# A change to a kernel

A Trainium2 kernel in Tile. Each change is traced through the code before it is run; then its result is given, and at the end why.

## The inputs

From the reference program:

~~~python
D_MODEL = 1024
BATCH = 1
SEQ = 256
DEPTH = 1
HEAD_DIM = 64
SCALE = HEAD_DIM ** -0.5
EPS = 1e-6
NEG = -1e30
DIL_PAIRS = ((128, 1), (512, 4), (2048, 16))
N_DIL_GROUPS = len(DIL_PAIRS)
HEADS_A = 8
WIDTH_A = N_DIL_GROUPS * HEADS_A * HEAD_DIM
OUT_A = HEADS_A * HEAD_DIM
ROT_DIM_A = HEAD_DIM // 4
THETA_PARTIAL = 500000.0
HEADS_B_Q = 8
HEADS_B_KV = 2
WIDTH_B_Q = HEADS_B_Q * HEAD_DIM
WIDTH_B_KV = HEADS_B_KV * HEAD_DIM
OUT_B = WIDTH_B_Q
Q_BLOCK = 128
GRID_W = 64
THETA_AXIAL = 10000.0
N_BRANCHES = 2
IN_COLS = 3 * WIDTH_A + WIDTH_B_Q + 2 * WIDTH_B_KV + N_BRANCHES * D_MODEL
N_EXPERTS = 32
TOP_K = 4
D_FF = 1024
SWIGLU_LIMIT = 7.0
SWIGLU_ALPHA = 1.702
EXPERT_BLOCK = 128
DEPTH_2 = 2
N_MIXERS = 3
GDN_DK = 128
GDN_DV = 128
GDN_HEADS = D_MODEL // GDN_DK
GDN_CONV = 4
GDN_CHUNK = 64
GDN_QK = GDN_HEADS * GDN_DK
GDN_V = GDN_HEADS * GDN_DV
GDN_IN = 2 * GDN_QK + 2 * GDN_V + 2 * GDN_HEADS
MOBA_DH = 128
MOBA_HEADS = D_MODEL // MOBA_DH
MOBA_BLOCK = 256
def setup_inputs(seed=0):
    out = dict(first_inputs(seed))
    for name, value in second_inputs(seed + 1).items():
        if name != "x":
            out[name + "_2"] = value
    return out
def setup_inputs(seed=0):
    import zlib
    import numpy as np
    out = dict(_drawn_inputs(seed))
    spreads = {}
    factors = {'qn_a': 3.053,
     'kn_a': 5.092,
     'qn_b': 3.459,
     'b_gate_up': 4.705,
     'b_down': 5.343,
     'a_norm_g_2': 22.807}
    for name, (base, spread) in spreads.items():
        noise = np.random.default_rng([zlib.crc32(name.encode()), seed]).standard_normal(out[name].shape)
        drawn = base * np.exp(spread * noise) if base else spread * noise
        out[name] = jnp.asarray(drawn.astype(out[name].dtype))
    for name, factor in factors.items():
        out[name] = (out[name] * factor).astype(out[name].dtype)
    return out
~~~

## The kernel

This version passes the check below. Parts that the changes do not touch are left out, as marked.

~~~python
import math
from contextlib import ExitStack
import numpy as np
import concourse.bass as bass
import concourse.tile as tile
from concourse import mybir
from concourse.bass import ds
from concourse._compat import with_exitstack
F32 = mybir.dt.float32
F32R = mybir.dt.float32r
I32 = mybir.dt.int32
U32 = mybir.dt.uint32
AF = mybir.ActivationFunctionType
OP = mybir.AluOpType
AX = mybir.AxisListType
D = 1024
S = 256
# ... lines 18 to 26 stand in the diff
BIAS = 9
TAIL = 5
MANUAL = {mybir.EngineType.PE, mybir.EngineType.DVE, mybir.EngineType.Activation}
ALL = MANUAL | {mybir.EngineType.Activation, mybir.EngineType.Pool}
# ... lines 31 to 36 left out
A = 8
# ... lines 38 to 47 left out
def dense_tiles():
    first, second = [], []
    def cols(plan, w, c0, n=512, nk=8):
# ... lines 51 to 55 left out
    for br, w in enumerate(("w_proj_a", "w_proj_b")):
# ... lines 57 to 80 left out
    return first, second
def bcast(ap, n):
    return bass.AP(tensor=ap.tensor, offset=ap.offset, ap=[[0, n]] + [list(x) for x in ap.ap])
class Ring:
# ... lines 85 to 91 stand in the diff
        v = self._view(place, shape)
        for n, (dst, src) in enumerate(parts):
            self.nc.sync.dma_start(dst(v), src)
            if n in between:
# ... lines 96 to 113 stand in the diff
        return v
    def free(self, i=None):
# ... lines 116 to 145 stand in the diff
        gens = [g for g in gens if next(g, 0) is None]
@with_exitstack
def kernel_body(ctx: ExitStack, tc: tile.TileContext, a, out):
    nc = tc.nc
    P = nc.NUM_PARTITIONS
    cst = ctx.enter_context(tc.tile_pool(name="cst", bufs=1))
    ringp = ctx.enter_context(tc.tile_pool(name="ringp", bufs=1))
    psum = ctx.enter_context(tc.tile_pool(name="psum", bufs=2, space=bass.MemoryType.PSUM))
    def mm_tiles(n=2):
        return [psum.tile([128, 512], F32, name="mm", bufs=4) for _ in range(n)]
    plan = []
    same = lambda v: v
    first, second = dense_tiles()
    def plan_dense(w, tiles):
        at = 0
        for i, parts in enumerate(tiles):
# ... lines 162 to 164 left out
            if w is a["w_first"] and i == 0:
                plan.append(((nk, n), [(lambda v, k=k: v[:, k:k + 2], src[:, k:k + 2]) for k in range(0, nk, 2)]))
            else:
                plan.append(((nk, n), [(same, src)]))
    plan_dense(a["w_first"], first)
    n_block1 = len(plan)
    both = {}
    for e in range(NE + 1):
        if e < NE:
            for k in range(4):
                w = a["w_gate_up"][e, k // 2]
# ... lines 176 to 182 stand in the diff
        f = {NE - 2: 0, NE - 1: NE - 4, NE: NE - 2}.get(e, 0 if e % 2 else e - 2)
        if e and f >= 0 and (f or e == 2):
            w2 = lambda f, n: a["w_down"][f // 2, n][:, f % 2 * TILE:(f % 2 + 1) * TILE].rearrange("p (k c) -> p k c", k=8)
            for n in range(2):
                if n and e == NE:
                    for k0, ks in ((0, (0, 4)), (4, (4, 6, 8))):
                        plan.append(((8, 512), [(lambda v, o=4 * h + k - k0, m=k1 - k: v[:, o:o + m], w2(f + h, 1)[:, k:k1])
                                                for k, k1 in zip(ks, ks[1:]) for h in range(2)]))
                else:
                    both[len(plan)] = a["w_down"][f // 2, n]
                    for h in range(2):
                        plan.append(((8, 512), [(same, w2(f + h, n))]))
    n_moe = len(plan)
    plan_dense(a["w_second"], second)
    def const(name, shape, src, eng=nc.scalar):
        t = cst.tile(shape, F32, name=name)
        eng.dma_start(t, src)
        return t
# ... lines 201 to 214 stand in the diff
    sp1 = b1.enter_context(ExitStack())
# ... lines 216 to 230 stand in the diff
    nc.sync.dma_start(xp[0], a["xp"][:128, :])
# ... lines 232 to 240 stand in the diff
            nc.tensor.matmul(idle[:, :128], x, x, start=True, stop=True)
    def late(pool, shape, name, src):
        t = pool.tile(shape, F32, name=name, bufs=1)
        nc.sync.dma_start(t, src)
        return t
    def rsqrt(dst, src, scale, eps):
        n = dst.shape[-1]
# ... lines 248 to 251 left out
    class Halves:
        def __init__(self, n_tiles, unit, first=0):
# ... lines 254 to 286 left out
    def dense_tok(ps, xh, xl, hv, nk, n, unit, head=1, tail=1, hooks={}, mid=None):
        nu = nk // unit
        cuts = sorted({0, nu} | set(range(min(head, nu), max(nu - tail, 0) + 1)))
        for u0, u1 in zip(cuts, cuts[1:]):
            ws = [hv.get() for _ in range(u0, u1)]
            for t in range(2):
                for k in range(u0 * unit, u1 * unit):
                    wh, wl = ws[k // unit - u0]
                    u = k % unit
                    if mid and t and u1 == nu and u == 0:
                        mid(k // unit - u0)
                    hs = xh[:, k, t * 128:(t + 1) * 128]
                    ls = xl[:, k, t * 128:(t + 1) * 128]
                    o = ps[t][:, :n]
                    nc.tensor.matmul(o, hs, wh[:, u], start=k == 0, stop=False)
                    nc.tensor.matmul(o, hs, wl[:, u], start=False, stop=False)
                    nc.tensor.matmul(o, ls, wh[:, u], start=False, stop=k == nk - 1)
            for u in range(u0, u1):
                if u in hooks:
                    hooks[u]()
    def transposed(dst_fn, src, nd, evac):
        for k in range(0, nd, 2):
            pt = psum.tile([128, 2, 256], F32, name="tp")
# ... lines 310 to 314 left out
    def halves_T(dst_h, dst_l, src, t, n):
        pt = psum.tile([128, 4, 128], F32, name="tp")
        for k in range(4):
            nc.tensor.transpose(pt[:, k], src[:, (4 * n + k) * 128:(4 * n + k + 1) * 128], ident)
        v = lambda x: x[:, 4 * n:4 * n + 4, t * 128:(t + 1) * 128]
        nc.scalar.activation(v(dst_h), pt, AF.Copy)
        yield
        nc.vector.tensor_tensor(v(dst_l), pt, v(f32(dst_h)), op=OP.subtract)
    def drain(gen):
        for _ in gen:
            pass
    hT_h = rt.tile([128, 8, S], F32R)
    hT_l = rt.tile([128, 8, S], F32R)
    start = ctx.enter_context(ExitStack())
    start.enter_context(tc.manual_schedule(engines=ALL))
# ... lines 330 to 344 left out
    hv = Halves(1, 2, 2)
    hv.ahead = -1
# ... lines 347 to 378 left out
    products(0, 3, ("hh", "lh", "hl"))
    for u in (1, 2, 3):
        products(1, u, ("hh", "lh", "hl"))
    start.close()
    start = ctx.enter_context(ExitStack())
    start.enter_context(tc.manual_schedule(engines={mybir.EngineType.Pool}))
    gqk_b = att.tile([128, 2, 64], F32, bufs=1)
    nc.sync.dma_start(gqk_b[:, 0], bcast(a["qn_b"], 128))
    nc.sync.dma_start(gqk_b[:, 1], bcast(a["kn_b"], 128))
    rope_b = late(att, [128, 2, 2, 64], "rope_b", a["c_rope_b"].rearrange("(t p) (c d) -> p t c d", p=128, c=2))
    gqk_a = att.tile([128, 2, 3, 64], F32, bufs=1)
    nc.sync.dma_start(gqk_a[:, 0], bcast(a["qn_a"], 128))
    nc.sync.dma_start(gqk_a[:, 1], bcast(a["kn_a"], 128))
# ... lines 392 to 399 stand in the diff
    start.close()
    def head_factors(sqt, nh):
        s_ = wk.tile([128, 24], F32, name="ss")
        r_ = wk.tile([128, 24], F32, name="rs")
        for t in range(2):
            c = slice(t * nh, (t + 1) * nh)
            nc.vector.tensor_reduce(s_[:, c], sqt[:, t, :nh * 64].rearrange("p (h d) -> p h d", d=64),
                                    axis=AX.X, op=OP.add)
            rsqrt(r_[:, c], s_[:, c], 1.0 / 64, 1e-6)
# ... lines 409 to 433 left out
            pt = psum.tile([128, 2, 256], F32, name="tp")
# ... lines 435 to 465 left out
            pt = psum.tile([128, 2, 256], F32, name="tp")
# ... lines 467 to 473 left out
    def att_a(hp):
        q, k, v = QA[hp], KA[hp], VA[hp]
        Pm, PT = {}, {}
        def scores(h, t):
            sc = psum.tile([128, 512], F32, name="sc")
# ... lines 479 to 493 left out
        def flip(h):
            pt = att.tile([128, 8, 128], F32, name="pt")
            for half in range(2):
                tp = psum.tile([128, 4, 128], F32, name="tp")
# ... lines 498 to 523 left out
        o = psum.tile([128, 256], F32, name="sc")
# ... lines 525 to 528 left out
    def att_b(b):
        Pm, PT = {}, {}
        def scores(x):
            sc = psum.tile([128, 2, 256], F32, name="sc")
# ... lines 533 to 546 left out
        def flip(x):
            tp = psum.tile([128, 2, 256], F32, name="tp")
# ... lines 549 to 558 left out
        o = psum.tile([128, 256], F32, name="sc")
# ... lines 560 to 573 left out
    ps = mm_tiles()
    dense_tok(ps, hT_h, hT_l, Halves(1, 4), 8, 256, 4, hooks={0: rest[H1]})
# ... lines 576 to 580 left out
    hv = Halves(12, 2)
    for hp in range(4):
# ... lines 583 to 585 left out
        for g in range(3):
            ps = mm_tiles()
            dense_tok(ps, hT_h, hT_l, hv, 8, 384, 2, hooks=rest)
# ... lines 589 to 591 left out
            else:
                for t in range(2):
                    nc.scalar.activation(VA[hp][:, t].rearrange("p g c -> p (g c)"), ps[t][:, :384], AF.Copy)
        att_b(hp)
        att_a(hp)
    sp1.close()
    split = sp1.enter_context(tc.tile_pool(name="split1b", bufs=3, reuse_waits="tile"))
    depth = 2
# ... lines 600 to 612 stand in the diff
    def gates(br):
        hv = Halves(2, 2)
        gb = wk.tile([128, D], F32, name="gb", bufs=1)
# ... lines 616 to 622 stand in the diff
                nc.scalar.activation(sig[c][:, t], sig[c][:, t], AF.Sigmoid)
    def branch(br, oh, ol):
# ... lines 625 to 631 stand in the diff
                    nc.vector.tensor_tensor(m, ps[t], g, op=OP.mult)
                else:
                    nc.vector.tensor_tensor(g, ps[t], g, op=OP.mult)
                    nc.vector.tensor_tensor(m, m, g, op=OP.add)
    gates(0)
    branch(0, oA_h, oA_l)
    gates(1)
    branch(1, oB_h, oB_l)
    mT_h, mT_l = hT_h, hT_l
    def evac_m(k, pt):
        for kk in range(2):
            nat = pt[:, kk].rearrange("p (r j i) -> p i j r", r=4, j=4)
            v = lambda t: t[:, k + kk].rearrange("p (i j r) -> p i j r", j=4, r=4)
            nc.scalar.activation(v(mT_h), nat, AF.Copy)
            nc.vector.tensor_tensor(v(mT_l), nat, v(f32(mT_h)), op=OP.subtract)
    transposed(None, merged, 8, evac_m)
# ... lines 648 to 665 stand in the diff
    h2 = rt.tile([128, 2, D], F32, name="hT_h")
    def x1_sum(t, c, y):
        s_ = slice(c * 512, (c + 1) * 512)
        nc.vector.tensor_tensor(acc[:, t, s_], y, xn[t][:, s_], op=OP.add)
        nc.scalar.activation(scratch, acc[:, t, s_], AF.Square, accum_out=ssm[:, t, c:c + 1])
        nc.vector.tensor_tensor(xn[t][:, s_], acc[:, t, s_], g_ffn_row[:, s_], op=OP.mult)
        if c:
            nc.gpsimd.tensor_tensor(ssm[:, t, 0:1], ssm[:, t, 0:1], ssm[:, t, 1:2], op=OP.add)
            rsqrt(rsm[:, t:t + 1], ssm[:, t, 0:1], 1.0 / D, 1e-6)
    def x1_T(t, c):
        pt = psum.tile([128, 4, 128], F32, name="tp")
# ... lines 677 to 695 left out
        for _ in range(n):
            nc.tensor.matmul(idle[:, :128], ident, ident, start=True, stop=True)
    hv = Halves(2, 2)
    ps = mm_tiles()
# ... lines 700 to 705 left out
    ps = mm_tiles()
# ... lines 707 to 711 left out
    rkp = psum.tile([128, 2, NE], F32, name="sc")
    with tc.manual_schedule(engines=ALL):
        dense_tok(ps, mT_h, mT_l, hv, 8, 512, 2, tail=3, mid=first_half)
# ... lines 715 to 723 left out
        nc.tensor.matmul(rkp[:, 0], ltri, sel[:, 0], start=True, stop=True)
        nc.tensor.matmul(rkp[:, 1], ones, sel[:, 0], start=True, stop=False)
        keep_warm(7)
        nc.tensor.matmul(rkp[:, 1], ltri, sel[:, 1], start=False, stop=True)
        keep_warm(4)
# ... lines 729 to 760 stand in the diff
        nc.tensor.matmul(cnt, ones, sel[:, 1], start=False, stop=True)
        cmax = mp.tile([128, 1], F32, bufs=1)
        nc.vector.tensor_reduce(cmax, cnt, axis=AX.X, op=OP.max)
        nc.vector.tensor_copy(cmaxi, cmax)
        g4 = mp.tile([128, 2, 4], F32, bufs=1)
        gsum = mp.tile([128, 4], F32, bufs=1)
        nc.vector.tensor_tensor(g4, mx8[:, :, :4], mx8[:, :, 0:1].to_broadcast([128, 2, 4]), op=OP.subtract)
        nc.scalar.activation(g4, g4, AF.Exp)
        nc.vector.tensor_reduce(gsum[:, :2], g4, axis=AX.X, op=OP.add)
        nc.vector.reciprocal(gsum[:, 2:], gsum[:, :2])
        nc.vector.tensor_tensor(g4, g4, gsum[:, 2:, None].to_broadcast([128, 2, 4]), op=OP.mult)
# ... lines 772 to 806 stand in the diff
            for f in hooks.get(k, ()):
                f()
            xk = x(k)
            for h, w in enumerate(wt(k)):
                for n in range(2):
                    nc.tensor.matmul(ps[n][64 * h:64 * h + 64], xk, w[:, n * 512:(n + 1) * 512],
                                     start=k == 0, stop=k == 7, skip_group_check=True)
        for n in range(2):
            nc.scalar.activation(gu[:, n], ps[n], AF.Copy)
    def activate(act, bias, n):
        tp = psum.tile([128, 4, 128], F32, name="tp")
# ... lines 818 to 828 left out
    def add_rows(n, lhs):
        for t in range(2):
            o = psum.tile([128, 512], F32, name="sc")
            parts = lhs(t)
            for i, (l, r) in enumerate(parts):
                nc.tensor.matmul(o, l, r, start=i == 0, stop=i == len(parts) - 1)
            s_ = acc[:, t, n * 512:(n + 1) * 512]
            nc.vector.tensor_tensor(s_, s_, o, op=OP.add)
    def overflow():
        most = nc.values_load(cmaxi[0:1, 0:1], skip_runtime_bounds_check_because="only compared")
        with tc.If(most > 64):
            with tc.For_i(0, NE // 2, 1) as e2:
                for e1 in range(2):
                    e = e2 * 2 + e1
                    rke = mp.tile([128, 2, 1], F32, name="rke", bufs=1)
                    gme = mp.tile([128, 2, 1], F32, name="gme", bufs=1)
                    be = mp.tile([128, 16], F32, name="be", bufs=1)
                    nc.vector.tensor_copy(rke, rk[:, :, ds(e, 1)])
                    nc.vector.tensor_copy(gme, gm[:, :, ds(e, 1)])
                    nc.vector.tensor_copy(be, bgu[:, ds(e * 16, 16)])
# ... lines 849 to 860 stand in the diff
                                                    .rearrange("a p f -> p (a f)"))
                            return w_
                        def wt(k):
# ... lines 864 to 870 stand in the diff
                        for k in range(8):
                            w_ = weights(*((a["w_down"][ds(e2, 1)], n, e1 * TILE + k * 512) for n in range(2)))
# ... lines 873 to 887 stand in the diff
                            add_rows(n, lambda t: [(gT[:, t], y[:64, n])])
    def from_ring(k):
        w = ring.get() if k % 2 == 0 else ring.tiles[ring.at - 1]
        for h in range(2):
            yield w[:, k % 2, h * 1024:(h + 1) * 1024]
        if k % 2:
# ... lines 894 to 928 stand in the diff
            for k in range(8):
                for f in (hooks0, hooks)[n].get(k, ()):
                    f()
                for h in range(2):
                    nc.tensor.matmul(ps[n][64 * h:64 * h + 64], acts[e + h][:, k], w(h, k),
# ... lines 934 to 1008 stand in the diff
    class Stream:
        def __init__(self):
            self.q, self.cur, self.pos, self.ahead = [], None, 0, AHEAD
            self.n, self.pool = 0, 0
        def _emit(self):
            if self.cur is None:
                if ring.at not in ring.tiles:
                    return False
                self.pos, self.cur = 0, ring.get()
                self.unit = {256: 4, 1024: 1}.get(self.cur.shape[2], 2)
            src = self.cur[:, self.pos:self.pos + self.unit].rearrange("p a b -> p (a b)")
            n = src.shape[1]
# ... lines 1021 to 1039 left out
    hv = Stream()
    def feat_unit(ps, nf, unit, k):
        wh, wl = hv.get()
        for u in range(unit):
            for f in range(nf):
                c = slice(f * 128, (f + 1) * 128)
                o = ps(f)
                first = k + u == 0 and f % 2 == 0
# ... lines 1048 to 1058 left out
        def add(self, t, n, y):
            x = res_t[:, t, n * 512:(n + 1) * 512]
            nc.vector.scalar_tensor_tensor(x, x, ALPHA, y, op0=OP.mult, op1=OP.add)
# ... lines 1062 to 1082 left out
    def boundary(r, tail, ps, head):
        first, rest = [], {}
        def transpose(t, n):
            rest[t, n] = to_xT(t, n)
            next(rest[t, n])
# ... lines 1088 to 1097 left out
        hv.ahead = AHEAD
# ... lines 1099 to 1116 left out
    class OutProj:
        def __init__(self, oh, ol):
            self.oh, self.ol = oh, ol
        def first(self):
# ... lines 1121 to 1139 left out
        def second(self, ln, pool, head, row=None):
# ... lines 1141 to 1157 left out
    def ffn(i, ln, last, head):
        with tc.tile_pool(name="ff1_%d" % i, bufs=1, reuse_waits="tile") as fr, tc.tile_pool(name="ff2_%d" % i, bufs=2, reuse_waits="tile") as fw:
# ... lines 1160 to 1162 left out
            s_ = fw.tile([128, 2, 256], F32, name="silu")
# ... lines 1164 to 1170 left out
            for j in range(1, 11):
# ... lines 1172 to 1175 left out
                s_ = fw.tile([128, 2, 256], F32, name="silu")
# ... lines 1177 to 1198 left out
    def gdn(head):
        with tc.tile_pool(name="gd1", bufs=1, reuse_waits="tile") as gr, tc.tile_pool(name="gd2", bufs=2, reuse_waits="tile") as gw:
# ... lines 1201 to 1278 left out
                gp = psum.tile([128, 3, 8], F32, name="sc")
# ... lines 1280 to 1287 left out
                        rp = psum.tile([128, 4, 128], F32, name="sc")
# ... lines 1289 to 1355 left out
                    tq = psum.tile([128, 2, 2, 128], F32, name="tp")
# ... lines 1357 to 1364 left out
                tpv = psum.tile([128, 2, 2, 128], F32, name="tp")
# ... lines 1366 to 1385 left out
                    kk_ = psum.tile([128, 2, 2, 128], F32, name="sc")
# ... lines 1387 to 1403 left out
                    ps = psum.tile([128, 4, 64], F32, name="sc")
# ... lines 1405 to 1410 left out
                tx = psum.tile([128, 4, 64], F32, name="tp")
# ... lines 1412 to 1425 left out
                    ps = psum.tile([128, 4, 2, 64], F32, name="sc")
# ... lines 1427 to 1441 left out
                pw = psum.tile([128, 4, 128], F32, name="sc")
# ... lines 1443 to 1452 left out
                p0 = psum.tile([128, 2, 128], F32, name="sc")
# ... lines 1454 to 1457 left out
                p1 = psum.tile([128, 2, 128], F32, name="sc")
# ... lines 1459 to 1464 left out
                po = psum.tile([128, 2, 2, 128], F32, name="sc")
# ... lines 1466 to 1511 left out
                    to = psum.tile([128, 2, 256], F32, name="tp")
# ... lines 1513 to 1545 left out
    def moba(head):
        with tc.tile_pool(name="mo1", bufs=1, reuse_waits="tile") as gr, tc.tile_pool(name="mo2", bufs=2, reuse_waits="tile") as gw:
# ... lines 1548 to 1557 left out
            def heads(i, half, first=False):
# ... lines 1559 to 1567 left out
                tmp = gw.tile([128, 2, 4, 32], F32, name="rt")
# ... lines 1569 to 1573 left out
                T[i, half] = gw.tile([128, 4, S], F32, name="qT%d" % i)
                for h in range(0, 4, 2):
                    tp = psum.tile([128, 2, 256], F32, name="tp")
# ... lines 1577 to 1580 left out
            def values(half):
# ... lines 1582 to 1584 left out
                vs[half] = gw.tile([128, 2, 4, 128], F32, name="v")
                for t in range(2):
                    nc.scalar.activation(vs[half][:, t].rearrange("p h d -> p (h d)"), ps[t], AF.Copy)
            def scores(h):
                half, h4 = divmod(h, 4)
                sp = psum.tile([128, 2, 256], F32, name="sc")
# ... lines 1591 to 1609 left out
                tp = psum.tile([128, 3, 128], F32, name="tp")
# ... lines 1611 to 1615 left out
            def apply(h):
                half, h4 = divmod(h, 4)
                v, pt = vs[half], pts[h]
                o = psum.tile([128, 256], F32, name="sc")
                nc.tensor.matmul(o, v[:, 0, h4], pt[:, 0:2].rearrange("p a b -> p (a b)"), start=True, stop=False,
                                 skip_group_check=True)
# ... lines 1622 to 1646 left out
def host_layouts(inputs):
    f = np.float32
    A = {k: np.asarray(v) for k, v in inputs.items()}
    r = {}
    x = A["x"].reshape(S, D)
    r["x"] = x
    perm = np.arange(S).reshape(16, 4, 4).transpose(2, 1, 0).reshape(S)
    r["xp"] = x[perm]
    wi = A["w_in"]
# ... lines 1656 to 1663 stand in the diff
    W["w_proj_b"] = A["w_proj_b"].reshape(2, 4, 64, D).transpose(1, 0, 2, 3).reshape(512, D)
    r["norm_ffn_row"] = A["norm_ffn_g"]
    r["b_router"] = A["b_router"]
    r["b_gate_up"] = A["b_gate_up"].reshape(NE, 16, 128).transpose(2, 0, 1).reshape(128, NE * 16)
    r["c_iota"] = np.arange(64, dtype=f)
    r["c_ltri"] = np.triu(np.ones((128, 128), f), 1)
    r["norm_mix_g"] = A["norm_mix_g"]
    r["norm_ffn_g"] = A["norm_ffn_g"].reshape(8, 128).T
    r["qn_a"], r["kn_a"] = A["qn_a"], A["kn_a"]
    r["qn_b"], r["kn_b"] = A["qn_b"], A["kn_b"]
    r["b_gate"] = A["b_gate"].reshape(-1)
    r["c_ident"] = np.eye(128, dtype=f)
# ... lines 1676 to 1683 left out
    for T in range(2):
        rows = own == T
# ... lines 1686 to 1695 left out
    cc, sc = angles(t % 64, 16, 10000.0)
# ... lines 1697 to 1711 left out
    first, second = dense_tiles()
# ... lines 1713 to 1720 left out
    for l in range(6):
        b = i >> l
        m = (b[:, None] % 2 == 1) & (b[None, :] == b[:, None] - 1)
        lv.append(np.tile(m.T if l == 0 else m, (2, 1)))
    lv.append(np.tile(np.eye(64), (2, 1)))
# ... lines 1726 to 1745 left out
~~~

## The check

Each version is built for the chip and then run in the instruction-level simulator with its race detector on. The run must end, and the outputs must be finite and agree with the reference within bounds. A version can fail by a data race, a semaphore race, a deadlock, NaN or inf, wrong values, a read of memory that it has not written, or a refusal by the build. The simulator fills memory that was never written with NaN and refuses most reads of bytes that still belong to an earlier tile. Tile gives a tile its slot at its first write; tiles of one tag take their slots in the order in which the code first writes them, while other ready work may be reordered; a deadlock over slots is found when the kernel is built.

## Change 1, to the kernel above

~~~diff
--- before.py
+++ after.py
@@ -18,9 +18,9 @@
 NE = 32
 NEG = -1e30
 TILE = 4096
-PAIRS = 5
-APART = 4
-ATEND = 4
+PLACES = 11
+APART = 20
+ATEND = 8
 H1, H2 = 1, 3
 SP1 = 5
 OVER = 16
@@ -85,7 +85,7 @@
     def __init__(self, nc, plan, both, first, end):
         self.nc, self.plan, self.both, self.first, self.end = nc, plan, both, first, end
         self.tiles, self.at, self.next, self.home = {}, 0, 0, {}
-        self.pairs, self.kept = {}, ()
+        self.places, self.kept, self.half = [], (), None
     def _load(self, i, place, between={}):
         shape, parts = self.plan[i]
         self.home[i] = place
@@ -96,18 +96,20 @@
                 between[n]()
         self.tiles[i] = v
     def _view(self, place, shape):
-        return place[:, :int(np.prod(shape))].rearrange("p (a b) -> p a b", a=shape[0])
+        t, n = place
+        return t[:, n * TILE:n * TILE + int(np.prod(shape))].rearrange("p (a b) -> p a b", a=shape[0])
     def load(self, place, between={}):
         while self.next in self.tiles:
             self.next += 1
         if self.next < len(self.plan):
             self._load(self.next, place, between)
-    def ahead(self, i, places):
-        self.x0, self.xi, self.places = i, 0, places
-    def load_ahead(self):
-        if self.xi < len(self.places):
-            self._load(self.x0 + self.xi, self.places[self.xi])
-            self.xi += 1
+    def expert(self):
+        i = self.first + self.xi
+        self._load(i, self.places[self.xi])
+        self.xi += 1
+    def ahead(self):
+        if self.xi < 5:
+            self.expert()
     def get(self):
         v = self.tiles[self.at]
         self.at += 1
@@ -116,30 +118,34 @@
         i = self.at - 1 if i is None else i
         self.tiles[i] = None
         if self.first <= i < self.end:
-            self._refill(*divmod(i - self.first, 2))
+            self._refill(i, i + len(self.places))
         else:
             self.load(self.home[i])
-    def _refill(self, j, m):
-        old, i = self.first + 2 * j, self.first + 2 * (j + PAIRS)
+    def _refill(self, old, i):
+        place = self.home[old]
+        if old == self.out:
+            self.gone = place
+            return
+        i -= old > self.out
         if i >= self.end:
-            if any(self.home[old + m] is k for k in self.kept):
-                self.load(self.home[old + m])
+            if place in self.kept:
+                self.load(place)
             return
-        k = (j + PAIRS) % PAIRS
-        if callable(self.pairs[k]):
-            if not m:
-                return
-            self.pairs[k] = self.pairs[k]()
-        whole, halves = self.pairs[k]
-        if whole is None or i not in self.both or j < APART or i >= self.end - 2 * ATEND:
-            if m and self.home[old] is not halves[0]:
-                self._load(i, halves[0])
-            self._load(i + m, halves[m])
-        elif m:
-            self.nc.sync.dma_start(whole, self.both[i])
+        k = i - self.first
+        if k % 2 and self.half is not None:
+            t, n = self.half
+            self.half = None
+            self.nc.sync.dma_start(t[:, n * TILE:(n + 2) * TILE], self.both[i - 1])
             for h in range(2):
-                self.home[i + h] = halves[h]
-                self.tiles[i + h] = self._view(halves[h], self.plan[i + h][0])
+                self.home[i - 1 + h] = t, n + h
+                self.tiles[i - 1 + h] = self._view((t, n + h), self.plan[i - 1 + h][0])
+            return
+        beside = self.places[(self.places.index(place) + 1) % len(self.places)]
+        if (k % 2 == 0 and beside[0] is place[0] and beside[1] == place[1] + 1 and i in self.both
+                and APART <= k and i < self.end - ATEND):
+            self.half = place
+            return
+        self._load(i, place)
 def lockstep(*gens):
     gens = list(gens)
     while gens:
@@ -176,7 +182,7 @@
                 if k % 2 == 0:
                     both[len(plan)] = w
                 src = w[:, k % 2 * TILE:(k % 2 + 1) * TILE].rearrange("p (k c) -> p k c", k=2)
-                if len(plan) == n_block1 + 2 * PAIRS:
+                if len(plan) == n_block1 + PLACES:
                     plan.append(((2, 2048), [(lambda v, i=i: v[:, i:i + 1], src[:, i:i + 1]) for i in range(2)]))
                 else:
                     plan.append(((2, 2048), [(same, src)]))
@@ -201,14 +207,13 @@
     rt = ctx.enter_context(tc.tile_pool(name="resT", bufs=1, reuse_waits="tile"))
     rs1 = ctx.enter_context(ExitStack())
     res = rs1.enter_context(tc.tile_pool(name="res1", bufs=1))
-    ringx = rs1.enter_context(tc.tile_pool(name="ringx", bufs=1, reuse_waits="tile"))
     ring = Ring(nc, plan, both, n_block1, n_moe)
     def places(pool, n):
         t = pool.tile([128, n * TILE], F32, name="ring%d" % n)
-        return t, [t[:, i * TILE:(i + 1) * TILE] for i in range(n)]
-    kept, kept2 = places(ringp, 2)
-    _, (lone,) = places(ringx, 1)
-    ring.kept = kept2
+        return [(t, i) for i in range(n)]
+    three = places(ringp, 3)
+    ring.kept = three[:2]
+    ring.out = n_moe - 14
     right = ctx.enter_context(ExitStack())
     b1 = ctx.enter_context(ExitStack())
     wk = b1.enter_context(tc.tile_pool(name="wk1", bufs=2))
@@ -216,15 +221,14 @@
     split = sp1.enter_context(tc.tile_pool(name="split1", bufs=SP1))
     depth = SP1 - 1
     att = right.enter_context(tc.tile_pool(name="att", bufs=2, side="right"))
-    oA = res.tile([128, 2, 4, S], F32R, name="oA")
+    oA_h, oA_l = [res.tile([128, 4, S], F32R, name=n) for n in ("oA_h", "oA_l")]
     oB = res.tile([128, 2, 4, S], F32R, name="oB")
-    oA_h, oA_l, oB_h, oB_l = oA[:, 0], oA[:, 1], oB[:, 0], oB[:, 1]
+    oB_h, oB_l = oB[:, 0], oB[:, 1]
     mhalf = cst.tile([128, 32], F32)
     nc.gpsimd.memset(mhalf, -0.5)
-    one = cst.tile([1, 128], F32)
-    nc.gpsimd.memset(one, 1.0)
     ones = cst.tile([128, 128], F32)
     nc.gpsimd.memset(ones, 1.0)
+    one = ones[:1]
     xp = [att.tile([128, D], F32, name="pt") for t in range(2)]
     g_row = wk.tile([128, D], F32, name="tmp4")
     nc.scalar.dma_start(g_row[:1], a["norm_mix_g"][None, :])
@@ -232,9 +236,9 @@
     ident = const("ident", [128, 128], a["c_ident"])
     warm = cst.tile([128, 1], F32)
     nc.scalar.activation(warm, mhalf[:, 0:1], AF.Exp)
-    ring.load(kept2[1], {0: lambda: nc.sync.dma_start(xp[1], a["xp"][128:, :])})
-    ring.load(lone)
-    ring.load(kept2[0])
+    ring.load(three[2], {0: lambda: nc.sync.dma_start(xp[1], a["xp"][128:, :])})
+    ring.load(three[0])
+    ring.load(three[1])
     def stay_warm(n, x):
         idle = psum.tile([128, 512], F32, name="mm", bufs=4)
         for _ in range(n):
@@ -392,8 +396,6 @@
     rope_a = late(att, [128, 2, 2, 16], "rope_a", a["c_rope_a"].rearrange("(t p) (c d) -> p t c d", p=128, c=2))
     maskA = late(att, [128, 2, 512], "maskA", a["c_mask_a"].rearrange("(t p) k -> p t k", p=128))
     iota64 = const("iota64", [128, 64], bcast(a["c_iota"], 128), nc.sync)
-    ltri = const("ltri", [128, 128], a["c_ltri"], nc.sync)
-    b_router = const("b_router", [128, NE], bcast(a["b_router"], 128), nc.sync)
     g_ffn = const("g_ffn", [128, 8], a["norm_ffn_g"], nc.sync)
     wr = late(wk, [128, 8, NE], "wr", a["w_router"].rearrange("(k p) e -> p k e", p=128))
     nc.gpsimd.tensor_tensor(wr, wr, g_ffn[:, :, None].to_broadcast([128, 8, NE]), op=OP.mult)
@@ -600,13 +602,8 @@
     right.close()
     b2 = right
     extra = b2.enter_context(tc.tile_pool(name="extra", bufs=1, side="right", reuse_waits="tile"))
-    four, four4 = places(extra, 4)
-    _, (fifth,) = places(extra, 1)
-    ring.ahead(n_block1, four4 + [fifth])
-    for k in range(2):
-        ring.pairs[k] = four[:, 2 * k * TILE:2 * (k + 1) * TILE], four4[2 * k:2 * k + 2]
-    ring.pairs[2] = None, [fifth, lone]
-    ring.pairs[3] = kept, kept2
+    ring.places = places(extra, 5) + three
+    ring.xi = 0
     acc = cst.tile([128, 2, D], F32)
     merged = acc
     sig = {}
@@ -616,7 +613,7 @@
         tc.keep_in_program_order(nc.gpsimd.dma_start(gb, bcast(a["b_gate"][br * D:(br + 1) * D], 128)))
         for c in range(2):
             ps = mm_tiles()
-            dense_tok(ps, hT_h, hT_l, hv, 8, 512, 2, hooks={1: ring.load_ahead})
+            dense_tok(ps, hT_h, hT_l, hv, 8, 512, 2, hooks={1: ring.ahead})
             sig[c] = wk.tile([128, 2, 512], F32, name="tmp4")
             for t in range(2):
                 nc.vector.tensor_tensor(sig[c][:, t], ps[t], gb[:, c * 512:(c + 1) * 512], op=OP.add)
@@ -625,7 +622,7 @@
         hv = Halves(1, 2)
         for c in range(2):
             ps = mm_tiles()
-            dense_tok(ps, oh, ol, hv, 4, 512, 2, hooks={0: ring.load_ahead} if br + c == 0 else {})
+            dense_tok(ps, oh, ol, hv, 4, 512, 2, hooks={0: ring.ahead} if br + c == 0 else {})
             for t in range(2):
                 m, g = merged[:, t, c * 512:(c + 1) * 512], sig[c][:, t]
                 if br == 0:
@@ -648,18 +645,20 @@
     xn = [wk.tile([128, D], F32, name="tmp4") for t in range(2)]
     for t in range(2):
         nc.sync.dma_start(xn[t], a["x"][t * 128:(t + 1) * 128, :])
-    x1T = res.tile([128, 2, 4, S], F32, name="oA")
-    x1T = [x1T[:, c] for c in range(2)]
+    x1T = [res.tile([128, 4, S], F32, name=n) for n in ("oA_h", "oA_l")]
     rows_ = res.tile([128, 2, D], F32, name="oB")
-    g_ffn_row, scratch = rows_[:, 0], rows_[:, 1, :512]
+    g_ffn_row, scratch, spare = rows_[:, 0], rows_[:, 1, :512], rows_[:, 1, 768:]
+    ltri, b_router = rows_[:, 1, 512:640], rows_[:, 1, 640:640 + NE]
+    lg = rows_[:, 1, 704:768].rearrange("p (t e) -> p t e", t=2)
+    nc.gpsimd.dma_start(ltri, a["c_ltri"])
+    nc.gpsimd.dma_start(b_router, bcast(a["b_router"], 128))
     nc.gpsimd.dma_start(g_ffn_row, bcast(a["norm_ffn_row"], 128))
     ssm = cst.tile([128, 2, 2], F32)
     rsm = cst.tile([128, 2], F32)
-    lg = cst.tile([128, 2, NE], F32)
     mx8 = cst.tile([128, 2, 8], F32)
     ix8 = cst.tile([128, 2, 8], U32)
     ixf = cst.tile([128, 2, 8], F32)
-    oh = cst.tile([128, 2, 4, NE], F32)
+    oh = spare.rearrange("p (t j e) -> p t j e", t=2, j=4)
     sel = cst.tile([128, 2, NE], F32)
     rk = cst.tile([128, 2, NE], F32)
     lps = [psum.tile([128, NE], F32, name="sc") for t in range(2)]
@@ -729,32 +728,30 @@
         nc.vector.scalar_tensor_tensor(rk, rkp, 1.0, sel, op0=OP.add, op1=OP.mult)
         nc.vector.tensor_scalar(rk, rk, -1.0, None, op0=OP.add)
     sp1.close()
-    more = [ExitStack(), ExitStack()]
-    def one_more(i):
-        pool = more[i].enter_context(tc.tile_pool(name="extra%d" % (2 + i), bufs=1, side="right", reuse_waits="tile"))
-        _, (p,) = places(pool, 1)
-        ring.load(p)
-    def side_by_side():
-        more[1].close()
-        more[0].close()
-        pool = b2.enter_context(tc.tile_pool(name="extra4", bufs=1, side="right", reuse_waits="tile"))
-        return places(pool, 2)
-    one_more(0)
+    def more(name, n):
+        pool = b2.enter_context(tc.tile_pool(name=name, bufs=1, side="right", reuse_waits="tile"))
+        for p in places(pool, n):
+            ring.places.append(p)
+            ring.xi = len(ring.places) - 1
+            ring.expert()
+    more("extra2", 1)
     b1.close()
-    one_more(1)
-    ring.pairs[4] = side_by_side
+    more("extra3", 2)
     mp = b2.enter_context(tc.tile_pool(name="mp", bufs=2, reuse_waits="tile"))
     gm = mp.tile([128, 2, NE], F32, bufs=1)
     cmaxi = mp.tile([128, 1], I32, bufs=1)
-    bgu = mp.tile([128, NE * 16], F32, bufs=1)
+    low = rt.tile([128, 2 * D], F32, name="hT_l")
+    xe = low[:, :D].rearrange("p (k c) -> p k c", k=8)
+    psel2 = low[:, D:D + 256].rearrange("p (t j c) -> p t j c", t=2, j=2)
+    gmT = low[:, D + 256:D + 512]
+    bgu = low[:, D + 512:]
     nc.gpsimd.dma_start(bgu, a["b_gate_up"])
-    bias = res.tile([128, 2, D], F32, name="oA")
-    b_down, gmT = bias[:NE, 0], bias[:NE, 1, :256]
-    nc.gpsimd.dma_start(b_down, a["b_down"])
-    xe = rt.tile([128, 8, 256], F32, name="hT_l")
-    gs = res.tile([128, 2, D], F32, name="oB")
-    gu = gs[:, 0].rearrange("p (n c) -> p n c", n=2)
-    small = gs[:, 1].rearrange("p (i j c) -> p i j c", i=4, j=4)
+    high = res.tile([128, D], F32, name="oA_l")
+    def act_of(e):
+        t, n = (high, 0) if e < NE - 2 else ring.gone
+        return t[:, n * TILE + 512 * (e % 2):n * TILE + 512 * (e % 2 + 1)].rearrange("p (k c) -> p k c", k=8)
+    gu = rows_[:, 0].rearrange("p (n c) -> p n c", n=2)
+    small = rows_[:, 1, :768].rearrange("p (i j c) -> p i j c", i=3, j=4)
     def gates_of_experts():
         cnt = psum.tile([128, NE], F32, name="sc")
         nc.tensor.matmul(cnt, ones, sel[:, 0], start=True, stop=False)
@@ -772,35 +769,37 @@
         for t in range(2):
             nc.vector.tensor_tensor(oh[:, t], oh[:, t], g4[:, t, :, None].to_broadcast([128, 4, NE]), op=OP.mult)
         nc.vector.tensor_reduce(gm, oh.rearrange("p t j e -> p t e j"), axis=AX.X, op=OP.add)
+        nc.gpsimd.dma_start(spare, a["b_down"])
     def down_bias():
+        g4 = gu[:, 0, :256].rearrange("p (t q e) -> p t q e", t=2, q=4)
+        nc.vector.tensor_copy(g4, gm[:, :, None, :].to_broadcast([128, 2, 4, NE]))
         tp = psum.tile([128, 2, 128], F32, name="tp")
         for t in range(2):
-            nc.tensor.transpose(tp[:NE, t], gm[:, t], ident)
-        nc.vector.tensor_copy(gmT, tp[:NE].rearrange("p a b -> p (a b)"))
+            nc.tensor.transpose(tp[:, t], gu[:, 0, t * 128:(t + 1) * 128], ident)
+        nc.vector.tensor_copy(gmT, tp.rearrange("p a b -> p (a b)"))
         for t in range(2):
             for n in range(2):
                 o = psum.tile([128, 512], F32, name="sc")
-                nc.tensor.matmul(o, gmT[:, t * 128:(t + 1) * 128], b_down[:, n * 512:(n + 1) * 512],
-                                 start=True, stop=True)
+                for q in range(2):
+                    p = slice(32 * (2 * n + q), 32 * (2 * n + q + 1))
+                    nc.tensor.matmul(o[:, q * 256:(q + 1) * 256], gmT[p, t * 128:(t + 1) * 128], spare[p],
+                                     start=True, stop=True, skip_group_check=True)
                 s_ = acc[:, t, n * 512:(n + 1) * 512]
                 nc.vector.tensor_tensor(s_, s_, o, op=OP.add)
-    def gather(rks, n, xe):
-        ps = mp.tile([128, 2, n, 64], F32, name="psel%d" % n, bufs=1)
-        for j in range(0, n, 2):
-            m = min(2, n)
-            for t in range(2):
-                nc.vector.tensor_tensor(ps[:, t, j:j + m], iota64[:, None, :].to_broadcast([128, m, 64]),
-                                        rks(t)[:, j:j + m, None].to_broadcast([128, m, 64]), op=OP.is_equal)
-        def chunk(k, j=0, m=n):
-            tp = psum.tile([128, 2, 256], F32, name="tp")
-            w = m * 64
+    def gather(rks, n, ps, xe):
+        for t in range(2):
+            nc.vector.tensor_tensor(ps[:, t], iota64[:, None, :].to_broadcast([128, n, 64]),
+                                    rks(t)[:, :, None].to_broadcast([128, n, 64]), op=OP.is_equal)
+        def chunk(k):
+            w = n * 64
+            tp = psum.tile([128, 2, w], F32, name="tp")
             for kk in range(2):
                 c = slice((k + kk) * 128, (k + kk + 1) * 128)
                 for t in range(2):
-                    r = ps[:, t, j:j + m].rearrange("p a b -> p (a b)")
-                    nc.tensor.matmul(tp[:, kk, :w], h2[:, t, c], r, start=t == 0, stop=t == 1)
-            nc.scalar.activation(xe[:, k:k + 2, j * 64:j * 64 + w], tp[:, :, :w], AF.Copy)
-        return ps, chunk
+                    r = ps[:, t].rearrange("p a b -> p (a b)")
+                    nc.tensor.matmul(tp[:, kk], h2[:, t, c], r, start=t == 0, stop=t == 1)
+            nc.scalar.activation(xe[:, k:k + 2], tp, AF.Copy)
+        return chunk
     def gate_up(x, wt, hooks={}):
         ps = mm_tiles()
         for k in range(8):
@@ -849,12 +848,13 @@
                     for w in range(1, 4):
                         rkw = mp.tile([128, 2, 1], F32, name="rkw", bufs=1)
                         nc.vector.tensor_scalar(rkw, rke, -64.0 * w, None, op0=OP.add)
-                        xo = mp.tile([128, 8, 64], F32, name="y2", bufs=1)
-                        _, chunk = gather(lambda t: rkw[:, t], 1, xo)
+                        yo = res.tile([128, D], F32, name="oA_h")
+                        xo = yo[:, :512].rearrange("p (k c) -> p k c", k=8)
+                        chunk = gather(lambda t: rkw[:, t], 1, spare[:, 128:].rearrange("p (t j c) -> p t j c", t=2, j=1), xo)
                         for k in range(0, 8, 2):
                             chunk(k)
                         def weights(*parts):
-                            w_ = gs[:, 0]
+                            w_ = rows_[:, 0]
                             n = 1024 // len(parts)
                             for i, (w, j, c) in enumerate(parts):
                                 nc.gpsimd.dma_start(w_[:, i * n:(i + 1) * n], w[:, j, :, c:c + n]
@@ -864,7 +864,7 @@
                             for h in range(2):
                                 yield weights((a["w_gate_up"][ds(e, 1)], k // 4, k % 4 * 2048 + h * 1024))
                         gate_up(lambda k: xo[:, k], wt)
-                        act = mp.tile([128, 8, 64], F32, name="y2", bufs=1)
+                        act = yo[:, 512:].rearrange("p (k c) -> p k c", k=8)
                         for n in range(2):
                             activate(act, be, n)
                         ps = mm_tiles()
@@ -873,15 +873,15 @@
                             for n in range(2):
                                 nc.tensor.matmul(ps[n][:64], act[:, k], w_[:, n * 512:(n + 1) * 512],
                                                  start=k == 0, stop=k == 7, skip_group_check=True)
-                        y = mp.tile([128, 2, 512], F32, name="y2", bufs=1)
+                        y = yo.rearrange("p (n c) -> p n c", n=2)
                         for n in range(2):
                             nc.scalar.activation(y[:64, n], ps[n][:64], AF.Copy)
-                        g = small[:, 3].rearrange("p a b -> p (a b)").rearrange("p (t c) -> p t c", t=2)
+                        g = spare[:, :128].rearrange("p (t c) -> p t c", t=2)
                         tp = psum.tile([128, 2, 128], F32, name="tp")
                         for t in range(2):
-                            nc.vector.tensor_scalar(g[:, t, :64], iota64, rkw[:, t], gme[:, t],
+                            nc.vector.tensor_scalar(g[:, t], iota64, rkw[:, t], gme[:, t],
                                                     op0=OP.is_equal, op1=OP.mult)
-                            nc.tensor.transpose(tp[:64, t], g[:, t, :64], ident)
+                            nc.tensor.transpose(tp[:64, t], g[:, t], ident)
                         gT = gu[:64, 0, :256].rearrange("p (t c) -> p t c", t=2)
                         nc.vector.tensor_copy(gT, tp[:64])
                         for n in range(2):
@@ -894,35 +894,32 @@
             ring.free()
     acts, group, pair = {}, {}, {}
     def select(e):
-        group["ps"], group["chunk"] = gather(lambda t: rk[:, t, e:e + 4], 4, xe)
-    def turn():
-        ps = group["ps"].rearrange("p t (j h) c -> p t j (h c)", h=2)
-        e = group["e"]
-        pT = mp.tile([128, 2, 2, 128], F32R, name="pT", bufs=1)
-        gc = mp.tile([128, 2], F32, name="gc", bufs=2)
-        tp = psum.tile([128, 2, 2, 128], F32, name="tp")
-        gp = psum.tile([128, 2, 2], F32, name="sc")
-        for j in range(2):
-            for t in range(2):
-                nc.tensor.transpose(tp[:, j, t], ps[:, t, j], ident)
-            for t in range(2):
-                nc.tensor.matmul(gp[:, j], ps[:, t, j], gm[:, t, e + 2 * j:e + 2 * j + 2], start=t == 0, stop=t == 1)
+        group["chunk"] = gather(lambda t: rk[:, t, e:e + 2], 2, psel2, xe)
+    def turn(e):
+        ps = psel2.rearrange("p t h c -> p t (h c)")
+        gc = mp.tile([128, 1], F32, name="gc", bufs=2)
+        pT = mp.tile([128, 2, 128], F32R, name="pT", bufs=1)
+        tp = psum.tile([128, 2, 128], F32, name="tp")
+        gp = psum.tile([128, 2], F32, name="sc")
+        for t in range(2):
+            nc.tensor.transpose(tp[:, t], ps[:, t], ident)
+        for t in range(2):
+            nc.tensor.matmul(gp, ps[:, t], gm[:, t, e:e + 2], start=t == 0, stop=t == 1)
         nc.scalar.activation(pT, tp, AF.Copy)
         for h in range(2):
-            nc.vector.tensor_copy(gc[64 * h:64 * h + 64], gp[64 * h:64 * h + 64, :, h])
-        group["pT"], group["gc"] = pT, gc
-    def rows(j, n):
-        y = mp.tile([128, 2, 512], F32R, name="y2", bufs=1)
-        gc = group["gc"][:, j:j + 1]
+            nc.vector.tensor_copy(gc[64 * h:64 * h + 64], gp[64 * h:64 * h + 64, h:h + 1])
+        group["gc"], group["pT"] = gc, pT
+    def rows(n):
+        y = res.tile([128, 2, 512], F32R, name="oA_h")
+        gc = group["gc"]
         nc.scalar.activation(y[:, 0], pair["ps"][n], AF.Copy, scale=gc)
         nc.vector.scalar_tensor_tensor(y[:, 1], pair["ps"][n], gc, f32(y[:, 0]), op0=OP.mult, op1=OP.subtract)
         pair["y"] = y
-    def combine(j, n):
+    def combine(n):
         y, pT = pair["y"], group["pT"]
-        add_rows(n, lambda t: [(pT[:, j, t], y[:, 0]), (pT[:, j, t], y[:, 1])])
+        add_rows(n, lambda t: [(pT[:, t], y[:, 0]), (pT[:, t], y[:, 1])])
     def down(e, hooks={}, hooks0={}):
         ps = pair["ps"] = mm_tiles()
-        j = e // 2 % 2
         for n in range(2):
             w2 = [ring.get(), ring.get()]
             w = lambda h, k: w2[k // 4][:, 4 * h + k % 4] if n and e == NE - 2 else w2[h][:, k]
@@ -934,75 +931,69 @@
                                      start=k == 0, stop=k == 7, skip_group_check=True)
             ring.free(ring.at - 2)
             ring.free(ring.at - 1)
-            rows(j, n)
+            rows(n)
     def half_of(e, n):
         def go():
             if n == 0:
-                acts[e] = (mp.tile([128, 8, 64], F32, name="act") if e < NE - 2 else
-                           bias[:, e % 2, 256:768].rearrange("p (k c) -> p k c", k=8))
+                acts[e] = act_of(e)
             activate(acts[e], bgu[:, e * 16:(e + 1) * 16], n)
         return go
     order_ = ExitStack()
     order_.enter_context(tc.manual_schedule(engines=ALL))
     select(0)
-    group["e"] = 0
     for k in (0, 2):
-        group["chunk"](k, 0, 2)
+        group["chunk"](k)
     for e in range(NE):
         hooks = {k: [] for k in range(8)}
         add = lambda k, f, *args: hooks[k].append(lambda: f(*args))
+        chunk = lambda k: group["chunk"](k)
         if e == 0:
-            add(1, group["chunk"], 4, 0, 2)
-            add(3, group["chunk"], 6, 0, 2)
+            add(1, chunk, 4)
+            add(3, chunk, 6)
             add(6, gates_of_experts)
-        elif e % 4 == 0:
-            add(1, lambda: group["chunk"](4))
-            add(4, lambda: group["chunk"](6))
-        if e == BIAS:
-            add(4, down_bias)
-        if e == 1:
-            for k in range(0, 8, 2):
-                add(7 if k > 3 else 5, group["chunk"], k, 2, 2)
+        elif e % 2 == 0:
+            add(1, chunk, 2)
+            add(3, chunk, 4)
+            add(5, chunk, 6)
         if e and e != OVER + 1:
             o = 0 if e % 2 and e > 2 else 2
             hooks[o].append(half_of(e - 1, 0))
             hooks[o + 1].append(half_of(e - 1, 1))
             if e % 2 and 2 < e < NE - 1:
-                add(3, combine, (e - 3) // 2 % 2, 1)
-        if e % 4 == 1:
-            add(6, turn)
-        if e % 4 == 3 and e < NE - 1:
-            add(4, select, e + 1)
-            add(5, lambda: group["chunk"](0))
-            add(7, lambda: group["chunk"](2))
-        o = e % 4 * 64
+                add(3, combine, 1)
+        if e == BIAS:
+            add(4, down_bias)
+        if e % 2 and e < NE - 1:
+            add(5, turn, e - 1)
+            add(6, select, e + 1)
+            add(7, chunk, 0)
+        o = e % 2 * 64
         gate_up(lambda k: xe[:, k, o:o + 64], from_ring, hooks)
         if e % 2 == 0 and 0 < e < NE - 2:
-            j = (e - 2) // 2 % 2
-            down(e - 2, {3: [lambda: combine(j, 0)]})
-        if e % 4 == 0:
-            group["e"] = e
+            down(e - 2, {3: [lambda: combine(0)]})
         if e == OVER:
-            combine(j, 1)
+            combine(1)
             for n in range(2):
                 half_of(e, n)()
             order_.close()
             overflow()
             order_.enter_context(tc.manual_schedule(engines=ALL))
-    xT_h = rt.tile([128, 8, S], F32R, name="hT_h")
-    xT_l = rt.tile([128, 8, S], F32R, name="hT_l")
     res_t = acc
+    xT = {}
     def to_xT(t, n):
-        return halves_T(xT_h, xT_l, res_t[:, t], t, n)
+        if not xT:
+            xT["h"], xT["l"] = [rt.tile([128, 8, S], F32R, name="hT_" + x) for x in "hl"]
+        return halves_T(xT["h"], xT["l"], res_t[:, t], t, n)
     def first_columns():
         for t in range(2):
             drain(to_xT(t, 0))
-    down(NE - 4, {3: [lambda: combine(0, 0)]}, {2 + n: [half_of(NE - 1, n)] for n in range(2)})
-    down(NE - 2, {3: [lambda: combine(1, 0)], 6: [first_columns]}, {3: [lambda: combine(0, 1)]})
-    combine(1, 1)
+    down(NE - 4, {3: [lambda: combine(0)]}, {2 + n: [half_of(NE - 1, n)] for n in range(2)})
+    down(NE - 2, {3: [lambda: combine(0)], 6: [first_columns]}, {3: [lambda: combine(1)], 5: [lambda: turn(NE - 2)]})
+    combine(1)
     for t in range(2):
         drain(to_xT(t, 1))
     order_.close()
+    xT_h, xT_l = xT["h"], xT["l"]
     right.close()
     rs1.close()
     splitp = ctx.enter_context(tc.tile_pool(name="split2", bufs=SPLITS, side="right", reuse_waits="tile"))
@@ -1656,8 +1647,8 @@
     W = {}
     W["w_in"] = np.concatenate([wi[:, :4608].reshape(D, 3, 3, 4, 128).transpose(0, 3, 1, 2, 4).reshape(D, 4608),
                                 wi[:, 4608:]], 1)
-    for n in ("w_router", "b_down"):
-        r[n] = A[n]
+    r["w_router"] = A["w_router"]
+    r["b_down"] = A["b_down"].reshape(NE, 4, 256).transpose(1, 0, 2).reshape(128, 256)
     r["w_gate_up"] = A["w_gate_up"].reshape(NE, 2, 4, 128, 2048).transpose(0, 1, 3, 2, 4).reshape(NE, 2, 128, 2 * TILE)
     r["w_down"] = A["w_down"].reshape(NE // 2, 2, 8, 128, 2, 512).transpose(0, 4, 3, 1, 2, 5).reshape(NE // 2, 2, 128, 2 * TILE)
     W["w_proj_a"], W["w_out"] = A["w_proj_a"], A["w_out"]
~~~

### Trace

1. Hunks, in order.
- Constants: `PLACES = 11`, `APART = 20`, `ATEND = 8`.
- `Ring`: places become `(tile, n)` tuples; refill is `i + len(self.places)`; one place leaves as `gone`; neighbouring places are paired through `half`.
- Plan: the split load moves to `n_block1 + PLACES`.
- `ringp` holds 3 places, `ringx` goes, `ring.out = n_moe - 14`.
- Tags `oA_h`, `oA_l` replace `oA`; `one = ones[:1]`.
- First loads go to `three[2]`, `three[0]`, `three[1]`.
- `ltri`, `b_router`, `lg`, `oh` move into `rows_` (tag `oB`).
- `extra` has 5 places, `extra2` 1, `extra3` 2.
- `low` (tag `hT_l`) holds `xe`, `psel2`, `gmT`, `bgu`; `high` (tag `oA_l`) holds activations.
- `b_down` is loaded into `spare`; `down_bias` uses K=32 matmuls.
- `gather`, `turn`, `rows`, `combine` and the loop work on pairs of experts; `overflow` uses `yo` and `spare`.
- `xT` is allocated late; the host lays `b_down` out as [128, 256].

2. Ring start. Do `three[0..2]` receive expert tiles 5, 6, 7? The dense tiles number 12 + 1 + 1 + 4 (w_in), 2 (projections) and 2 (w_out), so 22; the plan lines are partly left out. Dense tile i sits in `three[(i+2)%3]`, so tiles 19, 20, 21 free `three[0]`, `[1]`, `[2]`. `ahead` runs five times for k = 0..4, and `more` loads k = 8, 9, 10. Tile k therefore sits in place k mod 11.

3. Pairing. An even k sets `self.half` only if `beside` is the next slot of the same tile. The next free, k+1-11, releases exactly that slot, and then the two-tile DMA is issued. Places 4, 7, 8 and 10 have a neighbour in another tile and load singly. `down` frees `at - 2` before `at - 1`, which keeps the rotation.

4. Ring end. There are 128 + 64 = 192 tiles, so `out` is k = 178, place 2, the third gate-up tile of expert 30, freed at k-step 5 of e = 30. `act_of(30)` first runs at e = 31, hook 0, so `gone` is set by then. Old 177 loads 188, old 179 loads 189, old 181 loads 191. From old 182 (place 6) on, `i >= self.end`; places 6 and 5 are `kept` and feed the second plan. No tile is skipped.

5. Space in bytes per partition at the MoE stage. Ring 11 × 16384 = 180224; `rt` 16384; `res` 16384; `acc` 8192; sum 221184. Printed small `cst` tiles come to about 2240 and `mp` to about 1632, so about 225056. The same count for the passing version is 204800 + 4672 + 15456 = 224928. That already exceeds the usual 208 KiB figure, so the limit here is higher; the physical size is 229376. Growth is about 128 bytes. The builder's exact limit is not printed, so a refusal is possible but not shown.

6. `rows_` layout, row 1: `scratch` 0:512, `ltri` 512:640, `b_router` 640:672, `lg` 704:768, `spare` 768:1024. These are disjoint. `small` covers 0:768 and is first written in `half_of(0, 0)` at e = 1, after the rank matmuls have read `ltri`. All of it is one tile, so Tile tracks the overlap. The body of `activate` is left out; the only printed use of `small[:, 3]` was in `overflow`, and it is removed.

7. `spare`. It is `oh` until `tensor_reduce(gm, oh...)`, then takes the `b_down` DMA, is read at e = 9, and is reused by `overflow` at e = 16. Each write follows the last read of the earlier content.

8. Pair bookkeeping. At e = 1, `turn(0)` at hook 5 reads `psel2`, `select(2)` at hook 6 rewrites it, and `chunk 0` at hook 7 rewrites `xe[:, 0:2]`, last read at k-step 1. At e = 2, chunks 2, 4, 6 come at hooks 1, 3, 5, each before its k-step. `down(0)` uses `gc` and `pT` of pair 0. At e = 3, `combine(1)` at hook 3 precedes `turn(2)` at hook 5, so the single `pT` slot is free in time. At the tail, `down(28)` uses pair 28, and `down(30)` runs `combine(1)` at 3 and `turn(30)` at 5, before `rows(0)`. `y` on `oA_h` is always combined before the next `rows`.

9. `high`. `acts[e]` is written during e+1, after `down(e-2)` read the same half. Experts 30 and 31 go to `gone`, which leaves 28 and 29 intact for `down(28)`.

10. Late `xT`. `first_columns` takes `hT_l` at hook 6 of the last half. The last reads of `low` are `bgu` in `down(28)` and `psel2` in `turn(30)`, both earlier in program order, so no slot cycle forms.

11. `down_bias` values. `g4` overwrites `gu[:, 0, :256]` at hook 4 of e = 9, after hooks 0 and 1 read expert 8. The transpose puts the gate of expert e at partition 32q + e. The host row 32q + e holds columns 256q onward. `p` = 32(2n+q) matches output columns 512n + 256q. The second `start=True` clears bits, not data, and nothing accumulates, so the arithmetic is right.

12. `down_bias` banks. `o` is [128, 512] fp32, one 2 KiB bank. For n = 0, q = 0 reads `gmT[0:32]` and `spare[0:32]` and writes `o[:, 0:256]`; q = 1 reads partitions 32:64 and writes `o[:, 256:512]`. For n = 1 the starts are 64 and 96. The Trainium skill, TensorE: Matmul & The Clock Gate, states that the row tile follows the operands' start partition (0/32/64/96 are legal) and that K=32 matmuls in distinct row groups run concurrently. Both matmuls write all 128 partitions of one bank and are adjacent on the PE queue. Does anything hold the second back? The columns are disjoint, both are on TensorE, and Tile gives two TensorE instructions queue order only, naming different row tiles in one bank as the exception it does not cover. The Trainium skill, PSUM — Partial Sum Buffer, states that different row tiles must not access one bank at once and that such writes raise the collision error. `skip_group_check=True` adds no wait. The old code had one matmul per `o`; the existing `ps[n][64 * h:64 * h + 64]` pairs are column tiles, which may share a bank. The conflict is new and arises four times at e = 9, on every schedule.

13. Weighing. Steps 2 to 11 close on printed lines, apart from the space total of step 5, where a build refusal would come first but is only possible. The unordered row-tile writes of step 12 are certain once e = 9 is reached. The forecast is a PSUM bank conflict in `down_bias`, reported as a data race, with a build refusal as the second most likely outcome.

Verdict before the run: it fails with a data race (chance of passing: 17 in 100).

### Result

The version failed with a data race.

~~~text
PsumBankConflict: PSUM bank conflict (core 0): PE WRITE(sc_3754) and the earlier PE WRITE(sc_3754) both use PSUM bank 6, partitions 0-31, and nothing orders them: the earlier instruction is PE instruction #2063 and engine PE is only synchronized with PE instructions through #2062. PSUM collision: two Tensor Engine matmuls from different row tiles (stationary operands at SBUF partitions 0 and 32, tiling mode 32x128) write the same PSUM bank quadrant (partitions 0-127 and 0-127) without ordering. The PE array runs different row tiles of one tiling mode concurrently; on trn2 this is NRT error 1004 (PSUM_COLLISION) at 4 or more fp32 columns per matmul and silently wrong sums at 1-2 columns.
Prior Instruction I-3755 :  PE Matmult wait:S[DVE_49]>=533 out=[dt.float32@sc_3754_set:[[512, 128], [1, 256]]] in=[dt.float32@oB_2467_set+1792:[[2048, 32], [1, 256]], dt.float32@hT_l_2731_set+1280:[[2048, 32], [1, 128]]] start_tensor_calc=True stop_tensor_calc=True tile_size=(32, 128) tile_position=(0, 0) 
Current Instruction I-3756 :  PE Matmult out=[dt.float32@sc_3754_set+256:[[512, 128], [1, 256]]] in=[dt.float32@oB_2467_set+67328:[[2048, 32], [1, 256]], dt.float32@hT_l_2731_set+66816:[[2048, 32], [1, 128]]] start_tensor_calc=True stop_tensor_calc=True tile_size=(32, 128) tile_position=(32, 0)  update:S[PE_49]+=2
~~~

## Trying a fix

Step 12 found this. I-3755 at `tile_position=(0, 0)` is `q = 0`, I-3756 at `(32, 0)` is `q = 1`; both write `sc_3754`, bank 6, with PE known only through #2062. Here each row tile can be given its own PSUM tile; no other printed place splits one so.

~~~diff
--- before.py
+++ after.py
@@ -779,11 +779,9 @@
         nc.vector.tensor_copy(gmT, tp.rearrange("p a b -> p (a b)"))
         for t in range(2):
-            for n in range(2):
-                o = psum.tile([128, 512], F32, name="sc")
-                for q in range(2):
-                    p = slice(32 * (2 * n + q), 32 * (2 * n + q + 1))
-                    nc.tensor.matmul(o[:, q * 256:(q + 1) * 256], gmT[p, t * 128:(t + 1) * 128], spare[p],
-                                     start=True, stop=True, skip_group_check=True)
-                s_ = acc[:, t, n * 512:(n + 1) * 512]
+            for q in range(4):
+                p = slice(32 * q, 32 * (q + 1))
+                o = psum.tile([128, 256], F32, name="sc")
+                nc.tensor.matmul(o, gmT[p, t * 128:(t + 1) * 128], spare[p], start=True, stop=True)
+                s_ = acc[:, t, q * 256:(q + 1) * 256]
                 nc.vector.tensor_tensor(s_, s_, o, op=OP.add)
     def gather(rks, n, ps, xe):
~~~

Two live `sc` tiles never share a bank, and a third write waits for the Vector add that read the first, which itself waited for that matmul. Column block `q` still pairs with partitions 32q. Eight short-lived tiles replace four in the same two slots, each added before the next but one, so no deadlock follows. The remaining risk is a fault later than e = 9, in the new tail or `overflow`, that the stop hid. Chance of passing: 77 in 100.

The patched version passed the check.

The run confirms the patch: the conflict is gone and no later fault shows. It was not run on a chip. This cures the fault and leaves the change's layout whole, for it puts neighbouring row tiles in different banks; pieces two apart share a slot, and the wait for the add that frees it orders them. It gives up the 512-column adds: eight of 256 columns replace four of 512. Dropping `skip_group_check=True` is incidental and was not tested alone.

## Why change 1 failed

The rule is in the message and in the Trainium skill, PSUM — Partial Sum Buffer: different row tiles must not write one bank at once (the message names the bank quadrant, and both matmuls here write all four), and it is up to software to keep them apart. Disjoint columns do not lift it. Before the change each `o` in `down_bias` took a single matmul, so no second row tile could meet the first in its bank.

A run on a chip would go wrong too: at 256 fp32 columns the message gives error 1004 (not run on a chip).

The trace in hindsight. Step 12 decided it; its first pair is the one the message names. Step 3 says too much of places 4, 7 and 10: they load singly only for an even k, and for an odd k they can take the second half of a pair begun in places 3, 6 or 9; only place 8 is always single. Step 9 is right only for most even experts: for an odd `e` the earlier reader of the half is `down(e - 3)`, `acts[16]` is written at the end of e = 16 after `down(14)`, and `acts[31]` is written inside `down(28)`; each write still follows the last read of its half. Step 5 recounts with each printed tile rounded up to 32 bytes (`mp` 256 + 4 × 32 + 64 + 1024 + 160 = 1632, total 225056). The result settles step 5's doubt: the build found space. Step 2's count of 22 dense tiles rested on left-out plan lines, and step 6 on the unprinted body of `activate`. The patched version changes only `down_bias` and passed, so the check found no fault in the ring, `rows_`, `spare` or late `xT` code.

To carry over. When a matmul is split over row tiles, as with K=32 pieces whose operands start at partitions 0, 32, 64 or 96, check that no two pieces from different row tiles write the same quadrant of one PSUM bank without a wait that orders them. Disjoint columns and TensorE queue order do not keep them apart; a PSUM tile for each piece does.
